# A change to a kernel

A Trainium2 kernel in Tile for eight cores. Each change is traced through the code before it is run; then its result is given, and at the end why.

## The inputs

From the reference program:

~~~python
D_MODEL = 1024
BATCH = 1
SEQ = 512
DEPTH = 1
CHUNK = 64
EPS = 1e-6
LRU_WIDTH = D_MODEL
LRU_HEADS = 8
LRU_HEAD_DIM = LRU_WIDTH // LRU_HEADS
LRU_CONV = 4
LRU_C = 8.0
CONV_WIDTH = D_MODEL
CONV_GROUPS = 8
CONV_K = 3
N_BRANCHES = 2
IN_COLS = 2 * LRU_WIDTH + 3 * CONV_WIDTH + N_BRANCHES * D_MODEL
PEER_HEADS = 8
PEER_NKEYS = 128
PEER_N = PEER_NKEYS * PEER_NKEYS
PEER_DKEY = 256
PEER_HALF = PEER_DKEY // 2
PEER_TOPK = 16
PEER_BLOCK = 128
kernel_name = "hybrid_rglru_shortconv_peer"
_drawn_inputs = setup_float32
def setup_float32(seed: int = 0) -> dict:
    key = jax.random.key(0)
    ks = jax.random.split(key, 20)
    f = jnp.float32
    L = DEPTH
    def nrm(k, shape, scale):
        return jax.random.normal(k, shape, f) * scale
    x = nrm(ks[0], (BATCH, SEQ, D_MODEL), 1.0)
    norm1_g = 1.0 + nrm(ks[1], (L, D_MODEL), 0.02)
    w_in = nrm(ks[2], (L, D_MODEL, IN_COLS), D_MODEL ** -0.5)
    conv_a_w = nrm(ks[3], (L, LRU_CONV, LRU_WIDTH), LRU_CONV ** -0.5)
    conv_a_b = nrm(ks[4], (L, LRU_WIDTH), 0.01)
    w_a = nrm(ks[5], (L, LRU_HEADS, LRU_HEAD_DIM, LRU_HEAD_DIM), LRU_HEAD_DIM ** -0.5)
    b_a = nrm(ks[6], (L, LRU_WIDTH), 0.01)
    w_x = nrm(ks[7], (L, LRU_HEADS, LRU_HEAD_DIM, LRU_HEAD_DIM), LRU_HEAD_DIM ** -0.5)
    b_x = nrm(ks[8], (L, LRU_WIDTH), 0.01)
    a_init = jax.random.uniform(ks[9], (L, LRU_WIDTH), f, 0.9, 0.999)
    sig = a_init ** (1.0 / LRU_C)
    lru_lambda = jnp.log(sig) - jnp.log1p(-sig)
    conv_b_w = nrm(ks[10], (L, CONV_K, CONV_WIDTH), CONV_K ** -0.5)
    w_out = nrm(ks[11], (L, D_MODEL, D_MODEL), D_MODEL ** -0.5)
    norm2_g = 1.0 + nrm(ks[12], (L, D_MODEL), 0.02)
    peer_wq = nrm(ks[13], (L, D_MODEL, PEER_HEADS * PEER_DKEY), D_MODEL ** -0.5)
    peer_subkeys = nrm(ks[14], (L, PEER_HEADS, 2, PEER_NKEYS, PEER_HALF), PEER_HALF ** -0.5)
    peer_u = nrm(ks[15], (L, PEER_N, D_MODEL), D_MODEL ** -0.5)
    peer_v = nrm(ks[16], (L, PEER_N, D_MODEL), PEER_HEADS ** -0.5)
    final_g = 1.0 + nrm(ks[17], (D_MODEL,), 0.02)
    return {"x": x, "norm1_g": norm1_g, "w_in": w_in, "conv_a_w": conv_a_w, "conv_a_b": conv_a_b,
            "w_a": w_a, "b_a": b_a, "w_x": w_x, "b_x": b_x, "lru_lambda": lru_lambda,
            "conv_b_w": conv_b_w, "w_out": w_out, "norm2_g": norm2_g, "peer_wq": peer_wq,
            "peer_subkeys": peer_subkeys, "peer_u": peer_u, "peer_v": peer_v, "final_g": final_g}
def setup_float32(seed=0):
    import zlib
    import numpy as np
    out = dict(_drawn_inputs(seed))
    spreads = {}
    factors = {'b_a': 51.297, 'b_x': 38.198, 'final_g': 8.238}
    for name, (base, spread) in spreads.items():
        noise = np.random.default_rng([zlib.crc32(name.encode()), seed]).standard_normal(out[name].shape)
        drawn = base * np.exp(spread * noise) if base else spread * noise
        out[name] = __import__('jax').numpy.asarray(drawn.astype(out[name].dtype))
    for name, factor in factors.items():
        out[name] = (out[name] * factor).astype(out[name].dtype)
    return out
def setup_inputs():
    return {k: jnp.asarray(v).astype(jnp.bfloat16) for k, v in setup_float32(0).items()}
~~~

## The kernel

This version passes the check below.

~~~python
from concourse import mybir
import concourse.bass as bass
from concourse.masks import make_identity
BF = mybir.dt.bfloat16
F32 = mybir.dt.float32
U32 = mybir.dt.uint32
A = mybir.AluOpType
AF = mybir.ActivationFunctionType
AX = mybir.AxisListType
GROUPS = [list(range(8))]
EPS = 1e-6
def input_shard_spec():
    a = ("core_a", "core_b", "hbm")
    return {
        "conv_a_w": (None, None, a),
        "conv_a_b": (None, a),
        "w_a": (None, a, None, None),
        "b_a": (None, a),
        "w_x": (None, a, None, None),
        "b_x": (None, a),
        "lru_lambda": (None, a),
        "conv_b_w": (None, None, a),
        "peer_wq": (None, None, a),
        "peer_subkeys": (None, a, None, None, None),
        "peer_u": (None, a, None),
        "peer_v": (None, a, None),
    }
def kernel(tc, ins, outs):
    nc = tc.nc
    pid = nc.sync.partition_id()
    out = outs[0][0]
    E = mybir.EngineType
    with tc.sbuf_pool(name="sb", bufs=1) as sb, tc.psum_pool(name="ps", bufs=1) as ps:
        mgr = [sb.tile([128, 8, 32], BF, name=f"mgr{h}") for h in range(2)]
        xall = [sb.tile([128, 8, 8, 32], BF, name=f"xall{h}") for h in range(2)]
        pk = [sb.tile([128, 96], BF, name=f"pk{h}") for h in range(2)]
        gt = [sb.tile([128, 8, 256], BF, name=f"gt{m}") for m in range(4)]
        orx = [sb.tile([128, 1024], BF, name=f"orx{m}") for m in range(4)]
        fin = [sb.tile([128, 1024], BF, name=f"fin{m}") for m in range(4)]
        shared = [t[:] for t in mgr + xall + pk + gt + orx + fin]
        with tc.collective(replica_groups=GROUPS, shared_outs=shared, sems=18) as cc:
            sems = list(cc.sems)
            def send(dst, src, **how):
                sem = sems.pop(0)
                inc = cc.remote_dma_broadcast_einops(dst, src, remote_sem=sem, **how)
                cc.wait_inc(sem, inc, acquire=[dst])
            K = dict(tc=tc, nc=nc, ins=ins, out=out, sb=sb, ps=ps, pid=pid, send=send, mgr=mgr,
                     xall=xall, pk=pk, gt=gt, orx=orx, fin=fin)
            with tc.manual_schedule(engines={E.PE, E.DVE, E.Activation, E.SP, E.Pool}):
                with tc.sbuf_pool(name="arena", bufs=1) as arena:
                    body(arena=arena, **K)
def rstd(nc, sb, nhalf, ms, p, name):
    r = sb.tile([128, 1], F32, name=name)
    nc.gpsimd.tensor_tensor(out=r[0:p], in0=ms, in1=nhalf[0:p, 0:1], op=A.pow)
    return r
class At:
    def __init__(self, arena, offset):
        self.arena, self.offset = arena, offset
    def tile(self, shape, dtype, name, bufs=1):
        n = {BF: 2, F32: 4, U32: 4}[dtype]
        for s in shape[1:]:
            n *= s
        n = (n + 31) // 32 * 32
        if not hasattr(self, "seen"):
            self.seen = {}
        if name not in self.seen:
            self.seen[name] = self.offset
            self.offset += n * bufs
        return self.arena.tile(shape, dtype, name=name, bufs=bufs, offset=self.seen[name])
def body(*, tc, nc, ins, out, sb, arena, ps, pid, send, mgr, xall, pk, gt, orx, fin):
    V, S, T, P = nc.vector, nc.scalar, nc.tensor, nc.gpsimd
    ld = nc.sync.dma_start
    a_x, a_w, a_v, ea = At(arena, 0), At(arena, 16384), At(arena, 30720), At(arena, 63488)
    def mm_tile(name="mm", bufs=4):
        return ps.tile([128, 512], F32, name=name, bufs=bufs)
    def tp_tile():
        return ps.tile([128, 8, 128], BF, name="tp", bufs=2)
    lam = ea.tile([1, 128], BF, name="lam")
    nc.scalar.dma_start(out=lam[:], in_=ins["lru_lambda"][:, :])
    g1r = ea.tile([1, 1024], BF, name="g1r")
    nc.scalar.dma_start(out=g1r[:], in_=ins["norm1_g"][0:1, :])
    x = a_x.tile([128, 4, 1024], BF, name="x")
    xsrc = ins["x"][0].rearrange("(m p) d -> m p d", p=128)
    win = a_w.tile([128, 8, 7, 128], BF, name="win")
    wsrc = ins["w_in"][0].rearrange("(k p) (s c) -> s p k c", p=128, s=7)
    def ld_x(m):
        ld(out=x[:, m], in_=xsrc[m])
    def ld_w(s):
        ld(out=win[:, :, s], in_=wsrc[s][:, :, bass.ds(pid * 128, 128)])
    ld_x(0)
    ld_x(1)
    ld_w(0)
    ld_w(1)
    wa = ea.tile([128, 2, 128], BF, name="wa")
    ld(out=wa[:, 0], in_=ins["w_a"][0, 0])
    ld(out=wa[:, 1], in_=ins["w_x"][0, 0])
    ld_w(4)
    ld_x(2)
    ld_w(2)
    ld_x(3)
    for s in (3, 5, 6):
        ld_w(s)
    wout = a_v.tile([128, 8, 1024], BF, name="wout")
    wo_src = ins["w_out"][0].rearrange("(k p) d -> p k d", p=128)
    for q in range(4):
        ld(out=wout[:, 2 * q : 2 * q + 2], in_=wo_src[:, 2 * q : 2 * q + 2])
    xo = ea.tile([64, 1024], BF, name="xo")
    for m in range(4):
        ld(out=xo[m * 16 : m * 16 + 16], in_=ins["x"][0][bass.ds(pid * 16 + m * 128, 16), :])
    usrc = ins["peer_u"][0].rearrange("(e j) d -> j e d", j=128)
    ur = {}
    wq = sb.tile([128, 8, 256], BF, name="wq")
    def ld_u(e):
        ur[e] = a_v.tile([128, 2, 1024], BF, name="ur", bufs=4)
        ld(out=ur[e][:], in_=usrc[:, 2 * e : 2 * e + 2])
    ld_u(0)
    ld_u(1)
    ld(out=wq[:], in_=ins["peer_wq"][0].rearrange("(k p) c -> p k c", p=128))
    sk = ea.tile([128, 2, 128], BF, name="sk")
    ld(out=sk[:], in_=ins["peer_subkeys"][0, 0].rearrange("h n k -> n h k"))
    ld_u(2)
    ld_u(3)
    rows = ea.tile([18, 128], BF, name="rows")
    ident = sb.tile([128, 128], BF, name="ident")
    make_identity(nc, ident[:])
    nhalf = sb.tile([128, 1], F32, name="nhalf")
    P.memset(nhalf[:], -0.5)
    P.dma_start(out=rows[0:4], in_=ins["conv_a_w"][0])
    P.dma_start(out=rows[4:5], in_=ins["conv_a_b"][:, :])
    P.dma_start(out=rows[5:6], in_=ins["b_a"][:, :])
    P.dma_start(out=rows[6:7], in_=ins["b_x"][:, :])
    P.dma_start(out=rows[7:10], in_=ins["conv_b_w"][0])
    P.dma_start(out=rows[10:18], in_=ins["norm2_g"][0].rearrange("(k p) -> k p", p=128))
    onesb = sb.tile([128, 128], BF, name="onesb")
    V.memset(onesb[:], 1.0)
    onesf = sb.tile([32, 128], F32, name="onesf")
    V.memset(onesf[:], 1.0)
    xap = ea.tile([128, 515], BF, name="xap")
    V.memset(xap[:, 0:3], 0.0)
    cvp = ea.tile([128, 514], BF, name="cvp")
    V.memset(cvp[:, 0:2], 0.0)
    lt = mm_tile()
    T.matmul(lt[:, 0:1], lhsT=lam[:], rhs=onesb[0:1, 0:1], start=True, stop=True)
    sp = ea.tile([128, 1], F32, name="sp")
    S.activation(sp[:], lt[:, 0:1], AF.Softplus, scale=-1.0)
    c4 = ea.tile([128, 1], F32, name="c4")
    V.tensor_scalar(out=c4[:], in0=sp[:], scalar1=-4.0, scalar2=None, op0=A.mult)
    g1 = ea.tile([128, 1024], BF, name="g1")
    for d in range(2):
        gp = mm_tile()
        T.matmul(gp[:], lhsT=onesb[0:1, :], rhs=g1r[:, d * 512 : d * 512 + 512], start=True,
                 stop=True)
        V.tensor_copy(g1[:, d * 512 : d * 512 + 512], gp[:])
    wt = mm_tile("va", 2)
    for _ in range(24):
        T.matmul(wt[:, 0:128], lhsT=onesb[:], rhs=onesb[:], start=True, stop=True)
    warm = ea.tile([128, 1], F32, name="warm")
    S.activation(warm[:], sp[:], AF.Exp, scale=-1.0)
    ss = ea.tile([128, 4], F32, name="ss")
    mse = ea.tile([128, 4], F32, name="mse")
    xT = a_x.tile([128, 8, 512], BF, name="xT")
    junk = ea.tile([128, 1024], BF, name="junk")
    xn, r1 = {}, {}
    def squares(m):
        S.activation(junk[:], x[:, m], AF.Square, accum_out=ss[:, m : m + 1])
        P.tensor_scalar(out=mse[:, m : m + 1], in0=ss[:, m : m + 1], scalar1=1.0 / 1024,
                        scalar2=EPS, op0=A.mult, op1=A.add)
        r1[m] = rstd(nc, ea, nhalf, mse[:, m : m + 1], 128, f"r1{m}")
    def scale(m):
        xn[m] = ea.tile([128, 1024], BF, name="xn", bufs=2)
        for d in (0, 512):
            V.scalar_tensor_tensor(out=xn[m][:, d : d + 512], in0=x[:, m, d : d + 512],
                                   scalar=r1[m][:], in1=g1[:, d : d + 512], op0=A.mult,
                                   op1=A.mult)
    def flip(m, eng):
        for d in (0, 4):
            tp = tp_tile()
            for k in range(4):
                T.transpose(tp[:, k], xn[m][:, (d + k) * 128 : (d + k) * 128 + 128], ident[:])
            dst = xT[:, d : d + 4, m * 128 : m * 128 + 128]
            (V.tensor_copy if eng is V else S.copy)(dst, tp[:, 0:4])
    def proj(s, h, acc):
        for k in range(8):
            T.matmul(acc, lhsT=win[:, k, s], rhs=xT[:, k, h * 256 : h * 256 + 256], start=k == 0,
                     stop=k == 7)
    def f32t(name):
        return ea.tile([128, 256], F32, name=name, bufs=1)
    def bft(name):
        return ea.tile([128, 256], BF, name=name, bufs=1)
    vec = sb.tile([128, 18], F32, name="vec")
    hb = ea.tile([128, 2], F32, name="hb")
    dg = ea.tile([128, 7, 128], BF, name="dg")
    def vectors():
        vt = tp_tile()
        T.transpose(vt[:, 0, 0:18], rows[:], ident[0:18, 0:18])
        V.tensor_copy(vec[:], vt[:, 0, 0:18])
        for q, col in enumerate((0, 1, 2, 3, 7, 8, 9)):
            V.tensor_scalar(out=dg[:, q], in0=ident[:], scalar1=vec[:, col : col + 1],
                            scalar2=None, op0=A.mult)
        V.tensor_scalar(out=hb[:], in0=vec[:, 5:7], scalar1=0.5, scalar2=None, op0=A.mult)
    hh = ea.tile([128, 512], F32, name="hh")
    W = [dict() for _ in range(2)]
    def lru_conv(h):
        w, c = W[h], h * 256
        acc = mm_tile()
        for q in range(4):
            T.matmul(acc[:, 0:256], lhsT=dg[:, q], rhs=xap[:, c + q : c + q + 256], start=q == 0,
                     stop=q == 3)
        w["xc"] = bft(f"xc{h}")
        S.activation(w["xc"][:], acc[:, 0:256], AF.Identity, bias=vec[:, 4:5])
    def lru_gates(h):
        w = W[h]
        acc = mm_tile()
        for q in range(2):
            T.matmul(acc[:, q * 256 : q * 256 + 256], lhsT=wa[:, q], rhs=w["xc"][:], start=True,
                     stop=True)
        w["tr"], w["ti"] = f32t(f"tr{h}"), f32t(f"ti{h}")
        S.activation(w["tr"][:], acc[:, 0:256], AF.Tanh, scale=0.5, bias=hb[:, 0:1])
        w["tl"], w["al"] = f32t(f"tl{h}"), f32t(f"al{h}")
        S.activation(w["tl"][:], w["tr"][:], AF.Tanh, scale=c4[:], bias=c4[:])
        S.activation(w["al"][:], w["tr"][:], AF.Exp, scale=c4[:], bias=c4[:])
        S.activation(w["ti"][:], acc[:, 256:512], AF.Tanh, scale=0.5, bias=hb[:, 1:2])
        w["a2"] = f32t(f"a2{h}")
        V.tensor_tensor(out=w["a2"][:], in0=w["al"][:], in1=w["al"][:], op=A.mult)
        V.scalar_tensor_tensor(out=w["a2"][:], in0=w["a2"][:], scalar=1.0, in1=w["tl"][:],
                               op0=A.add, op1=A.mult)
        w["ix"] = f32t(f"ix{h}")
        V.scalar_tensor_tensor(out=w["ix"][:], in0=w["ti"][:], scalar=1.0, in1=w["xc"][:],
                               op0=A.add, op1=A.mult)
    def lru_root(h):
        w = W[h]
        w["sq"] = f32t(f"sq{h}")
        S.activation(w["sq"][:], w["a2"][:], AF.Sqrt, scale=-1.0)
    def lru_scan(h):
        w, c = W[h], h * 256
        V.scalar_tensor_tensor(out=w["ix"][:], in0=w["sq"][:], scalar=0.25, in1=w["ix"][:],
                               op0=A.mult, op1=A.mult)
        V.tensor_tensor_scan(hh[:, c : c + 256], w["al"][:], w["ix"][:],
                             0.0 if h == 0 else hh[:, c - 1 : c], A.mult, A.add)
    pga = ps.tile([128, 512], F32, name="va", bufs=2)
    def gate_in(h):
        w, c = W[h], h * 256
        proj(1, h, pga[:, c : c + 256])
    def gate_poly(h):
        w, c = W[h], h * 256
        w["g3"], w["th"], w["ga"] = f32t(f"g3{h}"), f32t(f"th{h}"), f32t(f"ga{h}")
        V.tensor_copy(w["ga"][:], pga[:, c : c + 256])
        V.tensor_tensor(out=w["g3"][:], in0=w["ga"][:], in1=w["ga"][:], op=A.mult)
        V.tensor_scalar(out=w["g3"][:], in0=w["g3"][:], scalar1=0.044715, scalar2=1.0, op0=A.mult,
                        op1=A.add)
        V.tensor_tensor(out=w["g3"][:], in0=w["g3"][:], in1=w["ga"][:], op=A.mult)
        S.activation(w["th"][:], w["g3"][:], AF.Tanh, scale=0.7978845608028654)
    def gate_out(h):
        w = W[h]
        V.scalar_tensor_tensor(out=w["g3"][:], in0=w["th"][:], scalar=1.0, in1=w["ga"][:],
                               op0=A.add, op1=A.mult)
    def xa_in(h):
        acc = mm_tile()
        proj(0, h, acc[:, 0:256])
        S.copy(xap[:, 3 + h * 256 : 259 + h * 256], acc[:, 0:256])
    def cv_in(h):
        w, c = W[h], h * 256
        acc = mm_tile()
        proj(4, h, acc[:, 0:256])
        w["cb"] = bft(f"cb{h}")
        S.copy(w["cb"][:], acc[:, 0:256])
        acc = mm_tile()
        proj(2, h, acc[:, 0:256])
        V.tensor_tensor(out=cvp[:, 2 + c : 258 + c], in0=acc[:, 0:256], in1=w["cb"][:], op=A.mult)
    def cv_conv(h):
        w, c = W[h], h * 256
        w["py"] = mm_tile("va", 2) if h == 0 else mm_tile()
        for q in range(3):
            T.matmul(w["py"][:, 0:256], lhsT=dg[:, 4 + q], rhs=cvp[:, c + q : c + q + 256],
                     start=q == 0, stop=q == 2)
    def cv_out(h):
        w = W[h]
        acc = mm_tile()
        proj(3, h, acc[:, 0:256])
        w["bb"] = bft(f"bb{h}")
        S.copy(w["bb"][:], acc[:, 0:256])
        w["yb"] = f32t(f"yb{h}")
    def cv_mul(h):
        w = W[h]
        V.tensor_tensor(out=w["yb"][:], in0=w["py"][:, 0:256], in1=w["bb"][:], op=A.mult)
    def sig(h, s):
        w = W[h]
        acc = mm_tile()
        proj(s, h, acc[:, 0:256])
        w[s] = f32t(f"sg{s}{h}")
        S.activation(w[s][:], acc[:, 0:256], AF.Tanh, scale=0.5)
    def merge_a(h):
        w = W[h]
        V.scalar_tensor_tensor(out=w["g3"][:], in0=w[5][:], scalar=1.0, in1=w["g3"][:], op0=A.add,
                               op1=A.mult)
    def merge(h):
        w, c = W[h], h * 256
        V.scalar_tensor_tensor(out=w["yb"][:], in0=w[6][:], scalar=1.0, in1=w["yb"][:], op0=A.add,
                               op1=A.mult)
        V.tensor_tensor(out=w["g3"][:], in0=w["g3"][:], in1=hh[:, c : c + 256], op=A.mult)
        mg = ea.tile([128, 8, 32], BF, name="mg", bufs=2)
        V.tensor_tensor(out=mg[:].rearrange("p s (m i) -> p m s i", m=2),
                        in0=w["g3"][:].rearrange("p (m s i) -> p m s i", m=2, s=8),
                        in1=w["yb"][:].rearrange("p (m s i) -> p m s i", m=2, s=8), op=A.add)
        send(mgr[h][:], mg[:], rearrange="R p S f -> S p R f")
    uT = sb.tile([128, 8, 16, 128], BF, name="uT")
    def uflip(e, eng):
        tp = tp_tile()
        for k in range(8):
            T.transpose(tp[:, k], ur[e // 2][:, e % 2, k * 128 : k * 128 + 128], ident[:])
        (V.tensor_copy if eng is V else S.copy)(uT[:, :, e], tp[:])
    skT = sb.tile([128, 2, 128], BF, name="skT")
    def kflip():
        tp = tp_tile()
        for hf in range(2):
            T.transpose(tp[:, hf], sk[:, hf], ident[:])
        V.tensor_copy(skT[:], tp[:, 0:2])
    xoT = ea.tile([128, 8, 64], BF, name="xoT")
    def oflip():
        tp = tp_tile()
        for k in range(8):
            T.transpose(tp[:, k, 0:64], xo[:, k * 128 : k * 128 + 128], ident[0:64, 0:64])
        V.tensor_copy(xoT[:], tp[:, :, 0:64])
    hhi = [sb.tile([128, 8, 32], BF, name=f"hhi{h}") for h in range(2)]
    hlo = [sb.tile([128, 8, 32], BF, name=f"hlo{h}") for h in range(2)]
    g2b = vec[:, 10:18].unsqueeze(2).broadcast_to([128, 8, 32])
    def wo_mm(h):
        w = W[h]
        acc = mm_tile()
        w["wo"] = acc[:, 0:256].rearrange("p (k t) -> p k t", t=32)
        for k in range(8):
            for r in range(8):
                T.matmul(w["wo"][:, k], lhsT=wout[:, r, k * 128 : k * 128 + 128],
                         rhs=mgr[h][:, r], start=r == 0, stop=r == 7)
    a_n = At(arena, 0)
    def norm2(h):
        w = W[h]
        hT = a_n.tile([128, 8, 32], F32, name=f"hT{h}")
        V.scalar_tensor_tensor(out=hT[:], in0=w["wo"], scalar=0.5,
                               in1=xoT[:, :, h * 32 : h * 32 + 32], op0=A.mult, op1=A.add)
        hsq = a_n.tile([128, 8, 32], BF, name=f"hsq{h}")
        V.tensor_tensor(out=hsq[:], in0=hT[:], in1=hT[:], op=A.mult)
        w["hT"], w["hsq"] = hT, hsq
    def norm2_sum(h):
        w = W[h]
        hT, hsq = w["hT"], w["hsq"]
        sm = mm_tile()
        for k in range(8):
            T.matmul(sm[0:32, 0:1], lhsT=hsq[:, k], rhs=onesb[:, 0:1], start=k == 0, stop=k == 7)
        hg = a_n.tile([128, 8, 32], F32, name=f"hg{h}")
        ms2 = a_n.tile([32, 1], F32, name=f"ms2{h}")
        V.tensor_scalar(out=ms2[:], in0=sm[0:32, 0:1], scalar1=1.0 / 1024, scalar2=EPS,
                        op0=A.mult, op1=A.add)
        r2 = rstd(nc, ea, nhalf, ms2[:], 32, f"r2{h}")
        V.tensor_tensor(out=hg[:], in0=hT[:], in1=g2b, op=A.mult)
        dr = a_n.tile([32, 32], F32, name=f"dr{h}")
        V.tensor_scalar(out=dr[:], in0=ident[0:32, 0:32], scalar1=r2[0:32], scalar2=None,
                        op0=A.mult)
        w["hg"], w["dr"] = hg, dr
    def norm2_out(h):
        w = W[h]
        hT, hg, dr = w["hT"], w["hg"], w["dr"]
        bc = mm_tile()
        T.matmul(bc[:, 0:32], lhsT=onesf[:], rhs=dr[:], start=True, stop=True)
        xs = a_n.tile([128, 8, 32], BF, name=f"xs{h}")
        V.tensor_tensor(out=xs[:], in0=hg[:],
                        in1=bc[:, 0:32].unsqueeze(1).broadcast_to([128, 8, 32]), op=A.mult)
        send(xall[h][:].rearrange("p r k f -> p r (k f)"), xs[:].rearrange("p k f -> p (k f)"),
             repeat="R p f -> S p R f")
        V.tensor_copy(hhi[h][:], hT[:])
        V.tensor_tensor(out=hlo[h][:], in0=hT[:], in1=hhi[h][:], op=A.subtract)
    qT = [sb.tile([128, 2, 2, 128], BF, name=f"qT{h}") for h in range(2)]
    def query(h):
        acc = mm_tile()
        for hf in range(2):
            o = acc[:, hf * 256 : hf * 256 + 256]
            for k in range(8):
                T.matmul(o, lhsT=wq[:, k, hf * 128 : hf * 128 + 128], rhs=xall[h][:, :, k, :],
                         start=k == 0, stop=k == 7)
            S.copy(qT[h][:, hf].rearrange("p m (r i) -> p m r i", i=16),
                   o.rearrange("p (r m i) -> p m r i", r=8, m=2))
    def scores(h):
        sc = mm_tile()[:].rearrange("p (m f n) -> p m f n", m=2, f=2)
        for m in range(2):
            for hf in range(2):
                T.matmul(sc[:, m, hf], lhsT=qT[h][:, hf, m], rhs=skT[:, hf], start=True, stop=True)
        return sc
    a_k = At(arena, 16384)
    def topk(h, sc):
        top = sb.tile([128, 2, 2, 16], F32, name="top", bufs=2)
        idx = sb.tile([128, 2, 2, 16], U32, name="idx", bufs=2)
        for m in range(2):
            for hf in range(2):
                s, t, x = sc[:, m, hf], top[:, m, hf], idx[:, m, hf]
                rest = a_k.tile([128, 128], F32, name="rest", bufs=2)
                V.max(t[:, 0:8], s)
                V.match_replace(rest[:], t[:, 0:8], s, -3.0e38)
                V.max_index(x[:, 0:8], t[:, 0:8], s)
                V.max(t[:, 8:16], rest[:])
                V.max_index(x[:, 8:16], t[:, 8:16], rest[:])
        idf = sb.tile([128, 2, 2, 16], F32, name="idf", bufs=1)
        V.tensor_scalar(out=idf[:, :, 0], in0=idx[:, :, 0], scalar1=128.0, scalar2=None, op0=A.mult)
        V.tensor_copy(idf[:, :, 1], idx[:, :, 1])
        cand = sb.tile([128, 2, 64], F32, name="cand", bufs=1)
        code = sb.tile([128, 2, 64], F32, name="code", bufs=1)
        for dst, src in ((cand, top), (code, idf)):
            for lo, a0, na, nb in ((0, 0, 1, 16), (16, 1, 3, 8), (40, 4, 4, 4), (56, 8, 8, 1)):
                sh = [128, 2, na, nb]
                V.tensor_tensor(
                    out=dst[:, :, lo : lo + na * nb].rearrange("p m (a b) -> p m a b", b=nb),
                    in0=src[:, :, 0, a0 : a0 + na].unsqueeze(3).broadcast_to(sh),
                    in1=src[:, :, 1, 0:nb].unsqueeze(2).broadcast_to(sh), op=A.add)
        best = sb.tile([128, 2, 16], F32, name="best", bufs=1)
        pos = sb.tile([128, 2, 16], U32, name="pos", bufs=1)
        for m in range(2):
            rest2 = sb.tile([128, 64], F32, name="rest2", bufs=2)
            V.max(best[:, m, 0:8], cand[:, m])
            V.match_replace(rest2[:], best[:, m, 0:8], cand[:, m], -3.0e38)
            V.max_index(pos[:, m, 0:8], best[:, m, 0:8], cand[:, m])
            V.max(best[:, m, 8:16], rest2[:])
            V.max_index(pos[:, m, 8:16], best[:, m, 8:16], rest2[:])
        sh = [128, 2, 16]
        dl = sb.tile(sh, F32, name="dl", bufs=1)
        V.tensor_tensor(out=dl[:], in0=best[:], in1=best[:, :, 0:1].broadcast_to(sh),
                        op=A.subtract)
        th = sb.tile(sh, F32, name="th", bufs=1)
        return dict(dl=dl, th=th, pos=pos, code=code)
    def topk_exp(w):
        S.activation(w["th"][:], w["dl"][:], AF.Tanh, scale=0.5)
    def topk_codes(w):
        sh, pos, code, th = [128, 2, 16], w["pos"], w["code"], w["th"]
        posb = sb.tile(sh, BF, name="posb", bufs=1)
        V.tensor_copy(posb[:], pos[:])
        eq = a_k.tile([128, 2, 64, 16], BF, name="eq")
        prd = a_k.tile([128, 2, 64, 16], F32, name="prd")
        pc = sb.tile(sh, F32, name="pc", bufs=1)
        for m in range(2):
            V.tensor_tensor(out=eq[:, m], in0=iot[:, 0:64],
                            in1=posb[:, m].unsqueeze(1).broadcast_to([128, 64, 16]),
                            op=A.is_equal)
        V.tensor_tensor(out=prd[:], in0=eq[:],
                        in1=code[:].unsqueeze(3).broadcast_to([128, 2, 64, 16]), op=A.mult)
        V.tensor_reduce(out=pc[:], in_=prd[:].rearrange("p m c k -> p m k c"), axis=AX.X, op=A.add)
        pci = sb.tile([128, 2, 2, 16], U32, name="pci", bufs=1)
        ijg = sb.tile([128, 2, 3, 16], BF, name="ijg", bufs=2)
        V.tensor_copy(pci[:, 0], pc[:])
        V.tensor_scalar(out=pci[:, 1], in0=pci[:, 0], scalar1=127, scalar2=None,
                        op0=A.bitwise_and)
        V.tensor_scalar(out=pci[:, 0], in0=pci[:, 0], scalar1=7, scalar2=None,
                        op0=A.logical_shift_right)
        V.tensor_copy(ijg[:, :, 0:2].rearrange("p m c k -> p c m k"), pci[:])
        den = sb.tile(sh, F32, name="den", bufs=1)
        V.tensor_scalar(out=den[:], in0=th[:], scalar1=-1.0, scalar2=1.0, op0=A.mult, op1=A.add)
        rden = sb.tile(sh, F32, name="rden", bufs=1)
        V.reciprocal(rden[:], den[:])
        ex = sb.tile(sh, F32, name="ex", bufs=1)
        V.scalar_tensor_tensor(out=ex[:], in0=th[:], scalar=1.0, in1=rden[:], op0=A.add,
                               op1=A.mult)
        zz = sb.tile([128, 2], F32, name="zz", bufs=1)
        V.tensor_reduce(out=zz[:], in_=ex[:], axis=AX.X, op=A.add)
        rz = sb.tile([128, 2], F32, name="rz", bufs=1)
        V.reciprocal(rz[:], zz[:])
        V.tensor_tensor(out=ijg[:, :, 2], in0=ex[:], in1=rz[:].unsqueeze(2).broadcast_to(sh),
                        op=A.mult)
        return ijg
    def picks(h, ijg):
        tq = tp_tile()
        for m in range(2):
            for c in range(3):
                T.transpose(tq[0:16, m * 3 + c], ijg[:, m, c], ident[:])
        psd = sb.tile([16, 8, 6, 16], BF, name="psd", bufs=2)
        S.copy(psd[:].rearrange("p s c i -> p c s i"),
               tq[0:16, 0:6].rearrange("p c (s i) -> p c s i", i=16))
        send(pk[h][:], psd[:].rearrange("p s c i -> p s (c i)"),
             rearrange="R k S f -> S (R k) f")
    la = At(arena, 63488)
    onehot = {}
    def gates(m):
        ijg = pk[m // 2][:].rearrange("p (m c i) -> p m c i", m=2, c=3)[:, m % 2]
        bc = lambda c: ijg[:, c].unsqueeze(1).broadcast_to([128, 128, 16])
        oa = la.tile([128, 128, 16], BF, name="oa", bufs=2)
        ob = la.tile([128, 128, 16], BF, name="ob", bufs=2)
        V.tensor_tensor(out=ob[:], in0=iot[:], in1=bc(1), op=A.is_equal)
        V.tensor_tensor(out=oa[:], in0=iot[:], in1=bc(0), op=A.is_equal)
        V.tensor_tensor(out=oa[:], in0=oa[:], in1=bc(2), op=A.mult)
        onehot[m] = oa, ob
    def gmat(m):
        oa, ob = onehot[m]
        gs = la.tile([128, 8, 16, 16], BF, name="gs", bufs=2)
        for q in range(4):
            gp = mm_tile()[:].rearrange("p (t i) -> p t i", t=4)
            for t in range(4):
                T.matmul(gp[:, t], lhsT=ob[:, :, 4 * q + t], rhs=oa[:, :, 4 * q + t],
                         start=True, stop=True)
            S.copy(gs[:, :, :, 4 * q : 4 * q + 4].rearrange("p s i t -> p t (s i)"), gp)
        send(gt[m][:], gs[:].rearrange("p s i t -> p s (i t)"), rearrange="R p S f -> S p R f")
    act = At(arena, 0).tile([128, 2, 16, 256], BF, name="act")
    def ublock(h, e):
        acc = mm_tile()
        for q in range(2):
            for k in range(8):
                T.matmul(acc[:, q * 256 : q * 256 + 256], lhsT=uT[:, k, e + q],
                         rhs=xall[h][:, :, k, :], start=k == 0, stop=k == 7)
        S.activation(act[:, h, e : e + 2].rearrange("p e t -> p (e t)"), acc[:],
                     AF.Gelu_apprx_tanh)
    hps = {}
    def gated(m):
        hp = la.tile([128, 16, 128], BF, name="hp", bufs=2)
        V.tensor_tensor(
            out=hp[:].rearrange("p e (r i) -> p e r i", i=16),
            in0=act[:, m // 2].rearrange("p e (r m i) -> p e r m i", r=8, m=2)[:, :, :, m % 2],
            in1=gt[m][:].rearrange("p r (e i) -> p e r i", i=16), op=A.mult)
        hps[m] = hp
    def vblock(m):
        hp = hps[m]
        os = la.tile([128, 1024], BF, name="os", bufs=2)
        acc = [mm_tile("va", 2) for _ in range(2)]
        for e in range(16):
            for d in range(2):
                T.matmul(acc[d][:], lhsT=hp[:, e], rhs=v[:, e, d * 512 : d * 512 + 512],
                         start=e == 0, stop=e == 15)
        S.copy(os[:, 0:512], acc[0][:])
        V.tensor_copy(os[:, 512:1024], acc[1][:])
        send(orx[m][:], os[:], rearrange="R (S i) f -> S (R i) f")
    ys = {}
    a_y = At(arena, 16384)
    def resid(m):
        ys[m] = [mm_tile() for _ in range(2)]
        c = m % 2 * 16
        for k in range(8):
            o = ys[m][k // 4][0:16, k % 4 * 128 : k % 4 * 128 + 128]
            T.matmul(o, lhsT=hhi[m // 2][:, k, c : c + 16], rhs=ident[:], start=k % 4 == 0,
                     stop=False, skip_group_check=True)
            T.matmul(o, lhsT=hlo[m // 2][:, k, c : c + 16], rhs=ident[:], start=False,
                     stop=False, skip_group_check=True)
    def finish(m):
        y = ys[m]
        for d in range(2):
            T.matmul(y[d][0:16], lhsT=sel[:], rhs=orx[m][:, d * 512 : d * 512 + 512], start=False,
                     stop=True, skip_group_check=True)
        yo = a_y.tile([16, 1024], BF, name="yo", bufs=2)
        yg = a_y.tile([16, 1024], F32, name="yg", bufs=2)
        s3 = la.tile([16, 3], F32, name="s3", bufs=2)
        S.activation(yo[:, 0:512], y[0][0:16], AF.Square, scale=1.0 / 32, accum_out=s3[:, 0:1])
        yj = a_y.tile([16, 512], BF, name="yj", bufs=2)
        V.tensor_tensor(out=yg[:, 512:1024], in0=y[1][0:16], in1=gf[:, 512:1024], op=A.mult)
        S.activation(yj[:], y[1][0:16], AF.Square, scale=1.0 / 32, accum_out=s3[:, 1:2])
        V.tensor_tensor(out=yg[:, 0:512], in0=y[0][0:16], in1=gf[:, 0:512], op=A.mult)
        V.tensor_scalar(out=s3[:, 2:3], in0=s3[:, 0:1], scalar1=s3[:, 1:2], scalar2=EPS,
                        op0=A.add, op1=A.add)
        r3 = rstd(nc, la, nhalf, s3[:, 2:3], 16, f"r3{m}")
        S.activation(yo[:, 0:512], yg[:, 0:512], AF.Copy, scale=r3[0:16])
        V.tensor_scalar(out=yo[:, 512:1024], in0=yg[:, 512:1024], scalar1=r3[0:16], scalar2=None,
                        op0=A.mult)
        send(fin[m][:], yo[:], repeat="R i f -> S (R i) f")
        ld(out=out[m * 128 : m * 128 + 128, :], in_=fin[m][:])
    squares(0)
    squares(1)
    scale(0)
    flip(0, S)
    scale(1)
    flip(1, S)
    vectors()
    xa_in(0)
    gate_in(0)
    squares(2)
    lru_conv(0)
    scale(2)
    cv_in(0)
    lru_gates(0)
    gate_poly(0)
    squares(3)
    lru_root(0)
    lru_scan(0)
    flip(2, S)
    scale(3)
    cv_out(0)
    cv_conv(0)
    cv_mul(0)
    gate_out(0)
    sig(0, 5)
    merge_a(0)
    flip(3, V)
    sig(0, 6)
    merge(0)
    iot = sb.tile([128, 128, 16], BF, name="iot")
    P.iota(iot[:], [[1, 128], [0, 16]], base=0, channel_multiplier=0,
           allow_small_or_imprecise_dtypes=True)
    sel = sb.tile([128, 16], BF, name="sel")
    with nc.allow_low_precision(reason="0/1 sums are exact"):
        V.tensor_reduce(out=sel[:], in_=ident[:].rearrange("p (r i) -> p i r", i=16),
                        axis=AX.X, op=A.add)
    xa_in(1)
    gate_in(1)
    lru_conv(1)
    cv_in(1)
    lru_gates(1)
    gate_poly(1)
    cv_conv(1)
    oflip()
    wo_mm(0)
    norm2(0)
    lru_root(1)
    cv_out(1)
    norm2_sum(0)
    cv_mul(1)
    lru_scan(1)
    sig(1, 5)
    norm2_out(0)
    gate_out(1)
    merge_a(1)
    sig(1, 6)
    merge(1)
    kflip()
    for e in range(4):
        uflip(e, S if e % 2 else V)
    query(0)
    wo_mm(1)
    norm2(1)
    sc0 = scores(0)
    norm2_sum(1)
    uflip(4, S)
    uflip(5, S)
    norm2_out(1)
    ld_u(4)
    ld_u(5)
    w0 = topk(0, sc0)
    for p in range(8):
        if p < 2:
            ld_u(6 + p)
        ublock(0, 2 * p)
        for e in (2 * p + 6, 2 * p + 7):
            if e < 16:
                uflip(e, S)
        if p == 3:
            topk_exp(w0)
            ijg0 = topk_codes(w0)
        if p == 4:
            query(1)
            sc1 = scores(1)
        if p == 6:
            picks(0, ijg0)
    seen = sb.tile([1, 8], BF, name="seen")
    ld(out=seen[:], in_=xall[1][0:1, 0, 0, 0:8])
    v = At(arena, 30720).tile([128, 16, 1024], BF, name="v")
    vsrc = ins["peer_v"][0].rearrange("(e j) d -> j e d", j=128)
    for e in range(8):
        ld(out=v[:, 2 * e : 2 * e + 2], in_=vsrc[:, 2 * e : 2 * e + 2])
    gf = la.tile([16, 1024], BF, name="gf")
    ld(out=gf[:], in_=ins["final_g"][:].rearrange("(o d) -> o d", o=1).broadcast_to([16, 1024]))
    w1 = topk(1, sc1)
    ublock(1, 0)
    topk_exp(w1)
    ijg1 = topk_codes(w1)
    gates(0)
    gates(1)
    for p in range(1, 8):
        ublock(1, 2 * p)
        if p == 2:
            picks(1, ijg1)
        if p == 5:
            gmat(0)
        if p == 6:
            gmat(1)
    gates(2)
    gated(0)
    gmat(2)
    gates(3)
    vblock(0)
    gated(1)
    gmat(3)
    vblock(1)
    gated(2)
    resid(0)
    finish(0)
    vblock(2)
    gated(3)
    resid(1)
    finish(1)
    vblock(3)
    resid(2)
    finish(2)
    resid(3)
    finish(3)
~~~

## The check

Each version is built for the chip and then run in the instruction-level simulator with its race detector on. The run must end, and the outputs must be finite and agree with the reference within bounds. A version can fail by a data race, a semaphore race, a deadlock, NaN or inf, wrong values, a read of memory that it has not written, or a refusal by the build. The simulator fills memory that was never written with NaN and refuses most reads of bytes that still belong to an earlier tile. Tile gives a tile its slot at its first write; tiles of one tag take their slots in the order in which the code first writes them, while other ready work may be reordered; a deadlock over slots is found when the kernel is built.

## Change 1, to the kernel above

~~~diff
--- before.py
+++ after.py
@@ -100,26 +100,23 @@
     ld_x(3)
     for s in (3, 5, 6):
         ld_w(s)
+    xo = ea.tile([64, 1024], BF, name="xo")
+    for m in range(4):
+        ld(out=xo[m * 16 : m * 16 + 16], in_=ins["x"][0][bass.ds(pid * 16 + m * 128, 16), :])
     wout = a_v.tile([128, 8, 1024], BF, name="wout")
     wo_src = ins["w_out"][0].rearrange("(k p) d -> p k d", p=128)
     for q in range(4):
         ld(out=wout[:, 2 * q : 2 * q + 2], in_=wo_src[:, 2 * q : 2 * q + 2])
-    xo = ea.tile([64, 1024], BF, name="xo")
-    for m in range(4):
-        ld(out=xo[m * 16 : m * 16 + 16], in_=ins["x"][0][bass.ds(pid * 16 + m * 128, 16), :])
     usrc = ins["peer_u"][0].rearrange("(e j) d -> j e d", j=128)
     ur = {}
-    wq = sb.tile([128, 8, 256], BF, name="wq")
     def ld_u(e):
         ur[e] = a_v.tile([128, 2, 1024], BF, name="ur", bufs=4)
         ld(out=ur[e][:], in_=usrc[:, 2 * e : 2 * e + 2])
-    ld_u(0)
-    ld_u(1)
-    ld(out=wq[:], in_=ins["peer_wq"][0].rearrange("(k p) c -> p k c", p=128))
+    wq = sb.tile([128, 8, 256], BF, name="wq")
     sk = ea.tile([128, 2, 128], BF, name="sk")
-    ld(out=sk[:], in_=ins["peer_subkeys"][0, 0].rearrange("h n k -> n h k"))
-    ld_u(2)
-    ld_u(3)
+    seen = sb.tile([1, 8], BF, name="seen")
+    def hold(ap):
+        ld(out=seen[:], in_=ap)
     rows = ea.tile([18, 128], BF, name="rows")
     ident = sb.tile([128, 128], BF, name="ident")
     make_identity(nc, ident[:])
@@ -249,6 +246,8 @@
         V.tensor_scalar(out=w["g3"][:], in0=w["g3"][:], scalar1=0.044715, scalar2=1.0, op0=A.mult,
                         op1=A.add)
         V.tensor_tensor(out=w["g3"][:], in0=w["g3"][:], in1=w["ga"][:], op=A.mult)
+    def gate_tanh(h):
+        w = W[h]
         S.activation(w["th"][:], w["g3"][:], AF.Tanh, scale=0.7978845608028654)
     def gate_out(h):
         w = W[h]
@@ -303,6 +302,7 @@
                         in0=w["g3"][:].rearrange("p (m s i) -> p m s i", m=2, s=8),
                         in1=w["yb"][:].rearrange("p (m s i) -> p m s i", m=2, s=8), op=A.add)
         send(mgr[h][:], mg[:], rearrange="R p S f -> S p R f")
+        hold(mg[0:1, 0, 0:8])
     uT = sb.tile([128, 8, 16, 128], BF, name="uT")
     def uflip(e, eng):
         tp = tp_tile()
@@ -321,8 +321,7 @@
         for k in range(8):
             T.transpose(tp[:, k, 0:64], xo[:, k * 128 : k * 128 + 128], ident[0:64, 0:64])
         V.tensor_copy(xoT[:], tp[:, :, 0:64])
-    hhi = [sb.tile([128, 8, 32], BF, name=f"hhi{h}") for h in range(2)]
-    hlo = [sb.tile([128, 8, 32], BF, name=f"hlo{h}") for h in range(2)]
+    hh2 = [sb.tile([128, 8, 32], BF, name=f"hh2{h}") for h in range(2)]
     g2b = vec[:, 10:18].unsqueeze(2).broadcast_to([128, 8, 32])
     def wo_mm(h):
         w = W[h]
@@ -332,43 +331,43 @@
             for r in range(8):
                 T.matmul(w["wo"][:, k], lhsT=wout[:, r, k * 128 : k * 128 + 128],
                          rhs=mgr[h][:, r], start=r == 0, stop=r == 7)
-    a_n = At(arena, 0)
+    a_ns = At(arena, 0), At(arena, 16384)
     def norm2(h):
         w = W[h]
-        hT = a_n.tile([128, 8, 32], F32, name=f"hT{h}")
+        hT = a_ns[h].tile([128, 8, 32], F32, name=f"hT{h}")
         V.scalar_tensor_tensor(out=hT[:], in0=w["wo"], scalar=0.5,
                                in1=xoT[:, :, h * 32 : h * 32 + 32], op0=A.mult, op1=A.add)
-        hsq = a_n.tile([128, 8, 32], BF, name=f"hsq{h}")
+        hsq = a_ns[h].tile([128, 8, 32], BF, name=f"hsq{h}")
         V.tensor_tensor(out=hsq[:], in0=hT[:], in1=hT[:], op=A.mult)
-        w["hT"], w["hsq"] = hT, hsq
+        hg = a_ns[h].tile([128, 8, 32], F32, name=f"hg{h}")
+        V.tensor_tensor(out=hg[:], in0=hT[:], in1=g2b, op=A.mult)
+        w["hT"], w["hsq"], w["hg"] = hT, hsq, hg
     def norm2_sum(h):
         w = W[h]
         hT, hsq = w["hT"], w["hsq"]
         sm = mm_tile()
         for k in range(8):
             T.matmul(sm[0:32, 0:1], lhsT=hsq[:, k], rhs=onesb[:, 0:1], start=k == 0, stop=k == 7)
-        hg = a_n.tile([128, 8, 32], F32, name=f"hg{h}")
-        ms2 = a_n.tile([32, 1], F32, name=f"ms2{h}")
+        ms2 = a_ns[h].tile([32, 1], F32, name=f"ms2{h}")
         V.tensor_scalar(out=ms2[:], in0=sm[0:32, 0:1], scalar1=1.0 / 1024, scalar2=EPS,
                         op0=A.mult, op1=A.add)
         r2 = rstd(nc, ea, nhalf, ms2[:], 32, f"r2{h}")
-        V.tensor_tensor(out=hg[:], in0=hT[:], in1=g2b, op=A.mult)
-        dr = a_n.tile([32, 32], F32, name=f"dr{h}")
+        dr = a_ns[h].tile([32, 32], F32, name=f"dr{h}")
         V.tensor_scalar(out=dr[:], in0=ident[0:32, 0:32], scalar1=r2[0:32], scalar2=None,
                         op0=A.mult)
-        w["hg"], w["dr"] = hg, dr
+        w["dr"] = dr
     def norm2_out(h):
         w = W[h]
         hT, hg, dr = w["hT"], w["hg"], w["dr"]
         bc = mm_tile()
         T.matmul(bc[:, 0:32], lhsT=onesf[:], rhs=dr[:], start=True, stop=True)
-        xs = a_n.tile([128, 8, 32], BF, name=f"xs{h}")
+        xs = a_ns[h].tile([128, 8, 32], BF, name=f"xs{h}")
         V.tensor_tensor(out=xs[:], in0=hg[:],
                         in1=bc[:, 0:32].unsqueeze(1).broadcast_to([128, 8, 32]), op=A.mult)
         send(xall[h][:].rearrange("p r k f -> p r (k f)"), xs[:].rearrange("p k f -> p (k f)"),
              repeat="R p f -> S p R f")
-        V.tensor_copy(hhi[h][:], hT[:])
-        V.tensor_tensor(out=hlo[h][:], in0=hT[:], in1=hhi[h][:], op=A.subtract)
+        hold(xs[0:1, 0, 0:8])
+        V.tensor_copy(hh2[h][:], hT[:])
     qT = [sb.tile([128, 2, 2, 128], BF, name=f"qT{h}") for h in range(2)]
     def query(h):
         acc = mm_tile()
@@ -529,9 +528,7 @@
         c = m % 2 * 16
         for k in range(8):
             o = ys[m][k // 4][0:16, k % 4 * 128 : k % 4 * 128 + 128]
-            T.matmul(o, lhsT=hhi[m // 2][:, k, c : c + 16], rhs=ident[:], start=k % 4 == 0,
-                     stop=False, skip_group_check=True)
-            T.matmul(o, lhsT=hlo[m // 2][:, k, c : c + 16], rhs=ident[:], start=False,
+            T.matmul(o, lhsT=hh2[m // 2][:, k, c : c + 16], rhs=ident[:], start=k % 4 == 0,
                      stop=False, skip_group_check=True)
     def finish(m):
         y = ys[m]
@@ -564,60 +561,71 @@
     xa_in(0)
     gate_in(0)
     squares(2)
+    gate_poly(0)
     lru_conv(0)
     scale(2)
     cv_in(0)
+    squares(3)
+    scale(3)
     lru_gates(0)
-    gate_poly(0)
-    squares(3)
+    iot = sb.tile([128, 128, 16], BF, name="iot")
+    P.iota(iot[:], [[1, 128], [0, 16]], base=0, channel_multiplier=0,
+           allow_small_or_imprecise_dtypes=True)
+    flip(2, V)
+    gate_tanh(0)
     lru_root(0)
     lru_scan(0)
-    flip(2, S)
-    scale(3)
     cv_out(0)
     cv_conv(0)
     cv_mul(0)
     gate_out(0)
     sig(0, 5)
     merge_a(0)
+    sig(0, 6)
     flip(3, V)
-    sig(0, 6)
     merge(0)
-    iot = sb.tile([128, 128, 16], BF, name="iot")
-    P.iota(iot[:], [[1, 128], [0, 16]], base=0, channel_multiplier=0,
-           allow_small_or_imprecise_dtypes=True)
+    ld_u(0)
+    ld_u(1)
+    ld(out=wq[:], in_=ins["peer_wq"][0].rearrange("(k p) c -> p k c", p=128))
+    ld(out=sk[:], in_=ins["peer_subkeys"][0, 0].rearrange("h n k -> n h k"))
+    oflip()
+    xa_in(1)
+    gate_in(1)
+    gate_poly(1)
+    lru_conv(1)
+    cv_in(1)
+    lru_gates(1)
+    gate_tanh(1)
+    lru_root(1)
+    wo_mm(0)
+    norm2(0)
+    cv_conv(1)
+    cv_out(1)
+    norm2_sum(0)
+    lru_scan(1)
+    cv_mul(1)
+    sig(1, 5)
+    norm2_out(0)
+    ld_u(2)
+    gate_out(1)
+    merge_a(1)
+    sig(1, 6)
+    merge(1)
+    ld_u(3)
     sel = sb.tile([128, 16], BF, name="sel")
     with nc.allow_low_precision(reason="0/1 sums are exact"):
         V.tensor_reduce(out=sel[:], in_=ident[:].rearrange("p (r i) -> p i r", i=16),
                         axis=AX.X, op=A.add)
-    xa_in(1)
-    gate_in(1)
-    lru_conv(1)
-    cv_in(1)
-    lru_gates(1)
-    gate_poly(1)
-    cv_conv(1)
-    oflip()
-    wo_mm(0)
-    norm2(0)
-    lru_root(1)
-    cv_out(1)
-    norm2_sum(0)
-    cv_mul(1)
-    lru_scan(1)
-    sig(1, 5)
-    norm2_out(0)
-    gate_out(1)
-    merge_a(1)
-    sig(1, 6)
-    merge(1)
+    uflip(0, S)
+    uflip(1, V)
     kflip()
-    for e in range(4):
-        uflip(e, S if e % 2 else V)
+    uflip(2, S)
+    uflip(3, V)
     query(0)
     wo_mm(1)
     norm2(1)
     sc0 = scores(0)
+    ublock(0, 0)
     norm2_sum(1)
     uflip(4, S)
     uflip(5, S)
@@ -628,20 +636,19 @@
     for p in range(8):
         if p < 2:
             ld_u(6 + p)
-        ublock(0, 2 * p)
+        if p:
+            ublock(0, 2 * p)
         for e in (2 * p + 6, 2 * p + 7):
             if e < 16:
                 uflip(e, S)
-        if p == 3:
+        if p == 4:
             topk_exp(w0)
             ijg0 = topk_codes(w0)
-        if p == 4:
             query(1)
             sc1 = scores(1)
         if p == 6:
             picks(0, ijg0)
-    seen = sb.tile([1, 8], BF, name="seen")
-    ld(out=seen[:], in_=xall[1][0:1, 0, 0, 0:8])
+    hold(xall[1][0:1, 0, 0, 0:8])
     v = At(arena, 30720).tile([128, 16, 1024], BF, name="v")
     vsrc = ins["peer_v"][0].rearrange("(e j) d -> j e d", j=128)
     for e in range(8):
~~~

### Trace

1. Inventory, in diff order.
- `xo` loads move ahead of `wout` on SP. The loads of `ur` 0–3, `wq` and `sk` leave the preamble. `seen` is made early and `hold(ap)` copies 8 elements into it.
- `gate_poly` loses its Tanh, which becomes `gate_tanh`.
- `merge` and `norm2_out` each gain a `hold`.
- `hhi`/`hlo` become one bf16 `hh2`, and `resid` issues one matmul per k.
- `a_n` at 0 becomes `a_ns`, at 0 for h=0 and 16384 for h=1. `hg` is computed in `norm2`.
- The call sequence is reordered: earlier `gate_poly`, `scale(3)` and iota; later `cv_conv(1)`; `ublock(0, 0)` before `norm2_sum(1)`; `topk_codes(w0)` at p == 4.

2. Arena bytes. `x` is 4·1024·2 = 8192 at 0–8192, `xT` 8·512·2 = 8192 at 8192–16384, and `win` 8·7·128·2 = 14336 at 16384–30720. `wout` is 30720–47104, and four `ur` slots of 4096 fill 47104–63488. Per h, the norm tiles are hT 1024, hsq 512, hg 1024, ms2 32, dr 128, xs 512: 3232 bytes. For h=0 they cover 0–3232, over `x` rows m=0 and 1. Is `x` still read? Its last reader is `scale(3)`, now well before `norm2(0)`. They never reach `xT`, which still serves `sig(1, 5)` and `sig(1, 6)`.

3. For h=1 the tiles cover 16384–19616, inside `win`. `norm2(1)` first writes hT1 there. The last `win` reader is `proj` in `sig(1, 6)`, and `merge(1)` and `wo_mm(1)` come between. The PE reads precede the `wo_mm(1)` result that the hT1 write consumes, so no PE instruction awaiting this V write sits ahead of them. Neither stale nor cyclic.

4. `a_k` also begins at 16384: `rest` 2·512 to 17408, `eq` 4096 to 21504, `prd` 8192 to 29696. Could `topk(0)` damage live h=1 data? `rest` covers exactly hT1, whose last reader is `V.tensor_copy(hh2[h][:], hT[:])` in `norm2_out(1)`, earlier on the same engine. `eq` covers hsq1, hg1, the h=1 ms2, dr1 and xs1. xs1 has two DMA readers, the send and `hold(xs[0:1, 0, 0:8])`; the release of a tile depends on all its accessors, so `eq` waits for both. SP before that hold has `ld_u(2)`, `hold(mg...)` and `ld_u(3)`, none needing `eq`. Closed.

5. `act` is 2·16·256·2 = 16384 at 0–16384, and its first write moves ahead of `norm2_sum(1)`. In the old layout hT1 lived at 0 and would still have been needed by `norm2_out(1)`. Now h=1 lives at 16384, so `act` displaces only x, xT and the h=0 norm tiles. Those end at `norm2_out(0)` and `sig(1, 6)`, with xs0 also read by its send and hold. Both are issued well before `ublock(0, 0)` in program order. Its operands: `uT` e=0,1 come from `uflip(0, S)` and `uflip(1, V)`, and `xall[0]` is already required by `query(0)`. Written before read.

6. SP queue, traced for a cycle: x, win, wa, xo, wout; hold(mg0); ur0, ur1, wq, sk; hold(xs0); ur2; hold(mg1); ur3; hold(xs1); ur4, ur5; ur6; ur7; hold(xall1); v. hold(mg0) needs `merge(0)`, which needs x, win, wa and the Pool/Activation loads, all ahead or on other queues. hold(xs0) needs `wo_mm(0)`, with `wout` ahead, and `oflip`, with `xo` ahead. hold(mg1) needs no `ur`. hold(xs1) comes after `uflip(0..5)` in the PE, V and S orders; those need ur0, ur1 and ur2, all ahead of it. `kflip` needs sk and `query(0)` needs wq: ahead.

7. Slots of `ur`: ur4 reuses ur0 after `uflip(0)` and `uflip(1)`, ur5 reuses ur1 after 2 and 3, ur6 reuses ur2 after 4 and 5, ur7 reuses ur3 after 6 and 7 at p=0. The first uflip on a reloaded slot is `uflip(8)` at p=1. At p=4, flips 14 and 15 read ur7. `v` waits for all of them; its first reader is `vblock(0)`. No cycle.

8. `hold` shapes: `mg[0:1, 0, 0:8]`, `xs[0:1, 0, 0:8]` and `xall[1][0:1, 0, 0, 0:8]` are all [1,8] bf16 SBUF, matching `seen`. Five writes hit the same 16 bytes. The Trainium skill's DMA page warns that two DMAs on one queue are not write-ordered; Tile tracks the write-after-write on `seen` and emits the waits. The reads beside a send's read do not conflict.

9. PSUM `mm`, four slots, around the moved `cv_conv(1)`, first written in the order wo0, py1, cv_out, sm, sig5, bc. At worst bc needs py1 freed by `cv_mul(1)`, which V runs before the xs multiply, with inputs from PE and S work ahead of bc. `lru_scan(1)` needs `sq`, made by `lru_root(1)` earlier on S. Later, in order: query, wo1, sc0, `ublock(0, 0)`, sm, bc, `ublock(0, 2)`. At worst the last waits for `topk(0)` to read sc0, which needs no later PE work. After sc1, ublocks p=5,6,7 and `ublock(1, 0)` follow, and at worst `ublock(1, 0)` waits on `topk(1)`; same conclusion.

10. `va`: wt, pga, then py0 in wt's slot. `gate_poly(0)` reads pga columns 0–256 before `gate_in(1)` writes 256–512; later start flags clear bits, not data, and the same-bank pair is serialized. `th` is created in `gate_poly`, written in `gate_tanh` and read in `gate_out`, for both h.

11. `xn` has two slots: xn3 replaces xn1 after `flip(1, S)`, while xn2 remains in the other until `flip(2, V)`. `flip(3, V)` comes after `sig(0, 6)`, but h=0 reads only xT columns 0–255; columns 384–511 are first read by `xa_in(1)`, after it. r1[3] on Pool precedes iota. Sound.

12. `topk_codes(w0)` at p=4: `topk_exp` writes `th` just before it, `iot` comes from the early iota, and `picks(0, ijg0)` is at p=6. The single-buffer `code`, `dl` and `th` are reused by `topk(1)` after those V and S reads.

13. `resid` with one matmul: k=0 and k=4 have `start` and clear their bank's bits; k=1,2,3 land on fresh columns and overwrite; `finish` adds the `sel` product. No column reads as unset. Numerically, the residual is rounded to bf16: at most about 2^-8 relative per element, comparable to the rounding of the bf16 output. Top-k is untouched, since `xs` uses the F32 `hT`. The bounds are not printed, so a small value risk remains.

14. `hg` moved: its inputs `hT` and `vec` are ready in `norm2`. SBUF shrinks by two 512-byte tiles. No operand changes engine legality: the V flips read PSUM and write SBUF, and Pool gains no PSUM operand.

15. Weighing: no certain or schedule-dependent fault was found. The riskiest access is the early first write of `act` over 0–16384, closed by `a_ns = At(arena, 0), At(arena, 16384)`, which takes the h=1 norm tiles out of its way. The single bf16 residual is the remaining doubt, and it is small. The forecast is a pass.

Verdict before the run: it passes the check (chance of passing: 86 in 100).

### Result

The version passed the check.

## Why change 1 passed

A near version deadlocked:

~~~text
concourse.bass_interp.DeadlockException: Deadlock detected!
Tile act_239 (needed by I-845, InstActivation from kernel.py::503) is waiting for a slot of tag 'offset=0 bytes=16384 bufs=1 align_bytes=32' of pool 'arena' (bufs=1); live tiles on the bytes of that tag's free slots: hT1_817, hg1_821.
If tiles on the same bytes must be live at the same time, give one of them other bytes, for example with offset= or a larger ring window.
Core 0, ins I-856, InstTensorScalarPtr from kernel.py::352 deadlocked waiting for instruction I-845, InstActivation from kernel.py::503 to start in instruction I-856
[cut]
~~~

From that version to this one:

~~~diff
--- before.py
+++ after.py
@@ -332,13 +332,13 @@
                 T.matmul(w["wo"][:, k], lhsT=wout[:, r, k * 128 : k * 128 + 128],
                          rhs=mgr[h][:, r], start=r == 0, stop=r == 7)
-    a_n = At(arena, 0)
+    a_ns = At(arena, 0), At(arena, 16384)
     def norm2(h):
         w = W[h]
-        hT = a_n.tile([128, 8, 32], F32, name=f"hT{h}")
+        hT = a_ns[h].tile([128, 8, 32], F32, name=f"hT{h}")
         V.scalar_tensor_tensor(out=hT[:], in0=w["wo"], scalar=0.5,
                                in1=xoT[:, :, h * 32 : h * 32 + 32], op0=A.mult, op1=A.add)
-        hsq = a_n.tile([128, 8, 32], BF, name=f"hsq{h}")
+        hsq = a_ns[h].tile([128, 8, 32], BF, name=f"hsq{h}")
         V.tensor_tensor(out=hsq[:], in0=hT[:], in1=hT[:], op=A.mult)
-        hg = a_n.tile([128, 8, 32], F32, name=f"hg{h}")
+        hg = a_ns[h].tile([128, 8, 32], F32, name=f"hg{h}")
         V.tensor_tensor(out=hg[:], in0=hT[:], in1=g2b, op=A.mult)
         w["hT"], w["hsq"], w["hg"] = hT, hsq, hg
@@ -349,9 +349,9 @@
         for k in range(8):
             T.matmul(sm[0:32, 0:1], lhsT=hsq[:, k], rhs=onesb[:, 0:1], start=k == 0, stop=k == 7)
-        ms2 = a_n.tile([32, 1], F32, name=f"ms2{h}")
+        ms2 = a_ns[h].tile([32, 1], F32, name=f"ms2{h}")
         V.tensor_scalar(out=ms2[:], in0=sm[0:32, 0:1], scalar1=1.0 / 1024, scalar2=EPS,
                         op0=A.mult, op1=A.add)
         r2 = rstd(nc, ea, nhalf, ms2[:], 32, f"r2{h}")
-        dr = a_n.tile([32, 32], F32, name=f"dr{h}")
+        dr = a_ns[h].tile([32, 32], F32, name=f"dr{h}")
         V.tensor_scalar(out=dr[:], in0=ident[0:32, 0:32], scalar1=r2[0:32], scalar2=None,
                         op0=A.mult)
@@ -362,5 +362,5 @@
         bc = mm_tile()
         T.matmul(bc[:, 0:32], lhsT=onesf[:], rhs=dr[:], start=True, stop=True)
-        xs = a_n.tile([128, 8, 32], BF, name=f"xs{h}")
+        xs = a_ns[h].tile([128, 8, 32], BF, name=f"xs{h}")
         V.tensor_tensor(out=xs[:], in0=hg[:],
                         in1=bc[:, 0:32].unsqueeze(1).broadcast_to([128, 8, 32]), op=A.mult)
~~~

The fragile place is the early `ublock(0, 0)`, called between `sc0 = scores(0)` and `norm2_sum(1)`. Its activation is the first write of `act`, which takes bytes 0–16384, and it stands ahead of the instructions that finish half 1 of the second norm.

At that moment hT1 and hg1 are already written by `norm2(1)` and still have readers to come in `norm2_out(1)`: the `xs` multiply reads hg1, and `V.tensor_copy(hh2[h][:], hT[:])` reads hT1.

The line that keeps this right is `a_ns = At(arena, 0), At(arena, 16384)`. It puts the h=1 tiles at 16384, over `win`, whose last reader, `sig(1, 6)`, precedes `norm2(1)`.

The near version had `a_n = At(arena, 0)` for both halves. Its message names that clash: act_239 waits for its slot with hT1_817 and hg1_821 live on its bytes. I-856, an InstTensorScalarPtr, waits for I-845, the activation, to start. By its line, 352 in the diff's numbering, I-856 is the `ms2` write in `norm2_sum(1)`, whose tile then also lay on `act`'s bytes. Without it `dr` is not made and `norm2_out(1)` cannot release those tiles.

The deciding rule comes from the message and the stated slot rule: a tile takes its slot at its first write and waits for live tiles on those bytes; that deadlocks when, as here, the last use of those tiles waits in turn for that first write.

The trace in hindsight. The forecast was right. Step 5 decided it: it named `act`'s early first write, hT1's old place on `act`'s bytes and the later need in `norm2_out(1)`; step 15 ranked it first. The near run confirms the pair and adds hg1.

Step 5 is false in "In the old layout hT1 lived at 0": one `At(arena, 0)` served both halves, so the six h=0 tiles took 0–3232 and hT1 began at 3232. That is still inside `act`'s 0–16384, so the step's conclusion stands.

Step 9's closing on `topk(1)` was brief. The pass settles that doubt, step 6's queue order and step 13's value bounds for the simulator; the chip was not run.

To carry over. When a block that first writes a large fixed-offset tile is moved ahead of another phase, list every tile on its bytes that is already written and still has readers after the new place, and confirm each has other bytes or a last use that does not wait, directly or through queue order, for that first write.
